# A change to a kernel

A Trainium2 kernel in raw Bass. Each change is traced through the code before it is run; then its result is given, and at the end why.

## The inputs

From the reference program:

~~~python
D_MODEL = 1024
BATCH = 1
SEQ = 256
DEPTH = 2
D_MIX = D_MODEL
GROUP_W = D_MIX // 4
HEAD_DIM = 64
GLA_HEADS = GROUP_W // HEAD_DIM
GLA_GATE_RANK = 16
GLA_GATE_NORMALIZER = 16.0
GLA_CHUNK = 64
FOX_HEADS = GROUP_W // HEAD_DIM
FOX_BLOCK = 128
SSM_HEADS = GROUP_W // HEAD_DIM
SSM_HEAD_DIM = HEAD_DIM
SSM_GROUPS = 2
SSM_STATE = 128
SSM_CONV = 4
SSM_CHUNK = 128
SSM_XBC = GROUP_W + 2 * SSM_GROUPS * SSM_STATE
SC_GROUPS = 4
SC_CONV = 3
D_FF = 2816
EPS = 1e-6
GLA_COLS = 4 * GROUP_W + GLA_GATE_RANK
FOX_COLS = 3 * GROUP_W + FOX_HEADS
SSM_COLS = GROUP_W + SSM_XBC + SSM_HEADS
SC_COLS = 3 * GROUP_W
IN_COLS = GLA_COLS + FOX_COLS + SSM_COLS + SC_COLS
NSA_HEADS = 8
NSA_KV_HEADS = 2
NSA_GROUP = NSA_HEADS // NSA_KV_HEADS
MOBA_HEADS = 8
MIX_WIDTH = (NSA_HEADS + MOBA_HEADS) * HEAD_DIM
ROT_DIM = HEAD_DIM // 4
ROPE_THETA = 500000.0
CMP_LEN = 32
CMP_STRIDE = 16
CMP_HIDDEN = 256
SLC_BLOCK = 64
SLC_TOPN = 16
WINDOW = 512
MOBA_BLOCK = 256
MOBA_TOPK = 3
def setup_inputs(seed=0):
    out = dict(first_inputs(seed))
    for name, value in second_inputs(seed + 1).items():
        if name != "x":
            out[name + "_2"] = value
    return out
def setup_inputs(seed=0):
    import zlib
    import numpy as np
    out = dict(_drawn_inputs(seed))
    spreads = {}
    factors = {'ffn1_norm': 3.231,
     'gla_b_gate': 3.86,
     'gla_norm': 8.0,
     'fox_b_forget': 2.673,
     'fox_q_norm': 6.02,
     'fox_k_norm': 7.46,
     'fox_out_norm': 4.628,
     'ssm_conv_b': 3.214,
     'ssm_norm': 4.972,
     'sc_out_norm': 5.037,
     'ffn2_norm': 5.89,
     'norm_ffn1_2': 8.0,
     'norm_mix_2': 8.0,
     'pos_ck_2': 8.0,
     'pos_cv_2': 18.985,
     'norm_ffn2_2': 8.0,
     'norm_final_2': 7.847}
    for name, (base, spread) in spreads.items():
        noise = np.random.default_rng([zlib.crc32(name.encode()), seed]).standard_normal(out[name].shape)
        drawn = base * np.exp(spread * noise) if base else spread * noise
        out[name] = jnp.asarray(drawn.astype(out[name].dtype))
    for name, factor in factors.items():
        out[name] = (out[name] * factor).astype(out[name].dtype)
    return out
~~~

## The kernel

This version passes the check below. Parts that the changes do not touch are left out, as marked.

~~~python
from contextlib import ExitStack
import numpy as np
import concourse.bass as bass
from concourse import mybir
F32 = mybir.dt.float32
F32R = mybir.dt.float32r
I32 = mybir.dt.int32
ALU = mybir.AluOpType
ACT = mybir.ActivationFunctionType
AX = mybir.AxisListType.X
P = 128
SEQ, D, FF, DEPTH = 256, 1024, 2816, 2
NT = SEQ // P
KD = D // P
GW, HD, H = 256, 64, 4
EPS = 1e-6
# ... lines 17 to 22 left out
FFN_SLOTS = 3 * STEPS
# ... lines 24 to 31 left out
N_SLOTS = DEPTH * (LAYER1 + LAYER2)
NCMP = 15
NCT = 16
MIX_W = 16640
SPARE = 8192
# ... lines 37 to 65 left out
def positions(mix):
    skips = [FFN_SLOTS + c for c in SKIPS[mix]]
    pos = [n + sum(n >= skip for skip in skips) for n in range(2 * FFN_SLOTS + mix)]
    assert pos[FFN_SLOTS + mix] % RING == 0 and (pos[-1] + 1) % RING == 0
    return pos
def columns(fields):
    at, out = 0, {}
# ... lines 73 to 84 left out
    def add(self, name, bank, by_slot=None, times=1):
# ... lines 86 to 91 left out
def ffn_turns(t, f, mixer):
# ... lines 93 to 95 left out
    end = FFN_SLOTS - 1 + f * (FFN_SLOTS + mixer)
    for T in range(NT):
        for half in range(2):
            t.add(("acc", f, T, half), 4 + 2 * T + half, by_slot=end if (T, half) == (NT - 1, 1) else None)
def out_turns(t, mixer):
    end = FFN_SLOTS + mixer - 1
    for T in range(NT):
        for half in range(2):
            t.add(("wo", T, half), 4 + 2 * T + half, by_slot=end if (T, half) == (NT - 1, 1) else None)
def first_turns():
# ... lines 106 to 109 left out
    t.add(("R", "mix"), 7)
# ... lines 111 to 127 left out
def second_turns():
# ... lines 129 to 132 left out
    t.add(("R", "mix"), 7)
# ... lines 134 to 147 left out
        for at, name, bank in ((GATES_TURNED, "gatesT", 7), (HID0_TURNED, ("hidT", 0), 7), (KC_DONE, "kc", 4), (CMP_SCORED, "cmp_s", 4),
                               (CMP_TURNED, "cmp_pt", 2), (HID1_TURNED, ("hidT", 1), 0), (VC_DONE, "vc", 1),
                               (CMP_WEIGHED, ("cmp_o", 0), 2), (CMP_WEIGHED, ("cmp_o", 1), 3)):
# ... lines 151 to 157 left out
class Layer:
    def __init__(self, l, blk):
# ... lines 160 to 164 left out
        self.deep = l + blk * DEPTH
        self.each = self.deep + 1
        self.slot0 = l * (LAYER2 if blk else LAYER1) + blk * DEPTH * LAYER1
    def bank(self, name):
        b, k, _, _ = self.turns.of[name]
        return b, self.l * self.turns.count[b] + (self.blk * DEPTH * TURNS1.count[b] + k)
    def fulls(self, name):
        b, _, k, _ = self.turns.of[name]
        return self.l * self.turns.fulls[b] + (self.blk * DEPTH * TURNS1.fulls[b] + k)
    def raw_use(self, n):
        place = self.pos[n] % RING
        per = [sum(p % RING == place for p in positions(m)) for m in (MIX1, MIX2)]
        return place, self.l * per[self.blk] + (self.blk * DEPTH * per[0] + sum(p % RING == place for p in self.pos[:n]))
# ... lines 178 to 184 left out
def build(nc, x_d, w_d, gain_d, last_gain_d, par1_d, par2_d, con_d, out_d):
    with ExitStack() as ctx:
# ... lines 187 to 193 left out
        x = sb("x", [P, NT, D])
        xs = sb("xs", [P, NT, D])
# ... lines 196 to 209 left out
        stat = sb("stat", [P, 256])
        mix = sb("mix", [P, MIX_W])
        kept = mix[:, 0:4 * SEQ].rearrange("p (s c n) -> p s c n", s=2, c=2)
# ... lines 213 to 247 left out
        def m1(name, width):
            return mix[:, M1_[name]:M1_[name] + width]
        def m2(name, width):
            return mix[:, M2_[name]:M2_[name] + width]
        s_x = [sem(f"x_loaded{half}") for half in range(2)]
        s_rest = sem("rest_of_con_loaded")
        s_con, s_par, s_gain, s_out = sem("con_loaded"), sem("par_loaded"), sem("gain_loaded"), sem("out_stored")
# ... lines 255 to 260 left out
        sq_done = sem("sq_done")
# ... lines 262 to 267 left out
        act_own, dve_own = sem("act_own"), sem("dve_own")
        sm_max = sem("sm_max")
        events = {}
        def ev(name):
            if name not in events:
                events[name] = sem(name)
            return events[name]
# ... lines 275 to 280 left out
        def wait_drained(eng, L, name):
            b, k = L.bank(name)
            eng.wait_ge(bank_read[b], k + 2)
# ... lines 284 to 287 left out
        def updated(eng, L, w, T, half):
            if w == 0:
                b, k = L.bank(("R", 0) if (T, half) == (NT - 1, 1) else ("acc", 0, T, half))
                eng.wait_ge(bank_read[b], k + 1)
            else:
                wait_drained(eng, L, ("acc", 0, T, half) if w == 1 else ("wo", T, half))
# ... lines 294 to 313 left out
            def step(self, ins):
                self.n += 1
                ins.then_inc(self.done, 1)
            def wait(self):
                self.eng.wait_ge(self.done, self.n)
            def link(self, ins):
                self.step(ins)
                self.wait()
# ... lines 322 to 325 left out
                c = (m == Q1) * 512
                return m2("qr", 1024)[:, c:c + 512]
            c = [M0, M1, M2, M3].index(m) * 512
            return m2("mr", 2048)[:, c:c + 512]
        y_sum = xs[:].rearrange("p t n -> p (t n)")[:, 0:1024]
        y_moba = xs[:].rearrange("p t n -> p (t n)")[:, 1024:2048]
        last_gain = mix[:, SPARE:SPARE + D]
        layers = [Layer(l, blk) for blk in range(2) for l in range(DEPTH)]
        behind = dict(zip(range(len(layers)), layers[1:]))
        block = ctx.enter_context(nc.Block())
        @block.sync
        def _(sp):
            def snap(value):
                return value if isinstance(value, int) else sp.snap(value)
            def load(L, n, i=0):
                place, uses = L.raw_use(n)
                slot = snap(L.slot0 + n + RING * i)
                free = snap(L.splits(L.before(n)) + RING * i)
                sp.wait_ge(split_done, free)
                sp.dma_start(raw[:, place, :], w_d[bass.ds(slot, 1)].rearrange("a p n -> (a p) n")).then_inc(s_raw[place], 16)
            def layer(l, blk):
                L = Layer(l, blk)
                mixer = MIX2 if blk else MIX1
                begun = L.deep == 0
                if begun:
                    for n in range(RING):
                        load(L, n)
                        if n < 2:
                            half = slice(n * 512, n * 512 + 512)
                            sp.dma_start(x[:, :, half], x_d[:, :, half]).then_inc(s_x[n], 16)
                with sp.Fori(0, FFN_SLOTS // RING - begun) as i:
                    for n in range(RING):
                        load(L, n, i + begun)
                row = snap(l + 0)
                done = snap(L.slot0 + RING)
                sp.wait_ge(slot_used, done)
                src, width = (par2_d, PAR2_W) if blk else (par1_d, PAR1_W)
                sp.dma_start(par[:, 0:width], src[bass.ds(row, 1)].rearrange("a p n -> (a p) n")).then_inc(s_par, 16)
                for n in range(FFN_SLOTS, FFN_SLOTS + mixer):
                    load(L, n)
                with sp.Fori(0, FFN_SLOTS // RING) as i:
                    for n in range(RING):
                        load(L, FFN_SLOTS + mixer + n, i)
                if L.deep == 2 * DEPTH - 1:
                    mixed = snap(L.slot0 + FFN_SLOTS + mixer + RING)
                    sp.wait_ge(slot_used, mixed)
                    sp.dma_start(last_gain, last_gain_d).then_inc(s_par, 16)
                row = snap(L.deep + 1)
                b, k = L.bank(("norm", 2, KD // 2 - 1))
                used = snap(k + 2)
                sp.wait_ge(bank_read[b], used)
                sp.dma_start(gain[:], gain_d[bass.ds(row, 1)].rearrange("a p n -> (a p) n")).then_inc(s_gain, 16)
            def last_uses(place):
                return (sum(p % RING == place for p in positions(MIX1)) + sum(p % RING == place for p in positions(MIX2))) * DEPTH
# ... lines 380 to 389 stand in the diff
            for place in range(RING):
                sp.wait_ge(s_raw[place], 16 * last_uses(place))
        @block.gpsimd
        def _(pool):
            def split_lo(L, n, i=0):
                place, _ = L.raw_use(n)
                pool.wait_ge(hi_done, L.slot0 + (n + 1) + RING * i)
                nc.gpsimd.tensor_tensor(wlo[:, place, :], raw[:, place, :], whi[:, place, :].bitcast(F32), ALU.subtract).then_inc(split_done, 1)
            pool.sem_inc(split_done, RING)
            for L in layers:
                mixer = MIX2 if L.blk else MIX1
                with pool.Fori(0, FFN_SLOTS // RING) as i:
                    for n in range(RING):
                        split_lo(L, n, i)
                for n in range(FFN_SLOTS, FFN_SLOTS + mixer):
                    split_lo(L, n)
                with pool.Fori(0, FFN_SLOTS // RING) as i:
                    for n in range(RING):
                        split_lo(L, FFN_SLOTS + mixer + n, i)
        @block.tensor
        def _(pe):
            def wait_slot(L, n, i=0):
                pe.wait_ge(split_done, L.splits(n) + RING * i)
            def fm_part(L, n, out, ks, w, start, stop, ready=None, wide=False):
                r = L.pos[n] % RING
                for k in ks:
                    both = turned_x(w, k)
                    if ready is not None and k % 2 == 0:
                        ready(k // 2)
                    hi, lo = whi[:, r, k * P:(k + 1) * P], wlo[:, r, k * P:(k + 1) * P]
                    if wide:
                        pe.matmul(out, hi, both.rearrange("p c n -> p (c n)"), start=start and k == 0, stop=False, skip_group_check=True)
                    else:
                        pe.matmul(out[:, 0:SEQ], hi, both[:, 0, :], start=start and k == 0, stop=False, skip_group_check=True)
                        pe.matmul(out[:, 0:SEQ], hi, both[:, 1, :], start=False, stop=False, skip_group_check=True)
                    mm = pe.matmul(out[:, 0:SEQ], lo, both[:, 0, :], start=False, stop=stop and k == KD - 1, skip_group_check=True)
                return mm
            def fm_tile(L, n, out, i=0, w=0, ready=None, midway=None, wide=False):
                wait_slot(L, n, i)
                fm_part(L, n, out, range(KD // 2), w, True, False, ready, wide)
                if midway is not None:
                    midway()
                fm_part(L, n, out, range(KD // 2, KD), w, False, True, ready, wide).then_inc(slot_used, 1)
            def head(L, w, n, first, second, wide=False):
                ready = lambda j: early_ready(pe, L, w, j)
                low, high = range(KD // 2), range(KD // 2, KD)
                wait_slot(L, n)
                fm_part(L, n, first, low, w, True, False, ready, wide)
                x_turned(L, w, 1)
                wait_slot(L, n + 1)
                fm_part(L, n + 1, second, low, w, wide, False, None, wide)
                fm_part(L, n, first, high, w, False, True, ready, wide).then_inc(slot_used, 1)
                fm_part(L, n + 1, second, high, w, False, True, None, wide).then_inc(slot_used, 1)
            def root_spread(L, w, name):
                out = claim(pe, L, name)
                pe.wait_ge(ev("root_ready"), 3 * L.deep + w + 1)
                for T in range(NT):
                    mm = pe.matmul(out[:, T * P:(T + 1) * P], stat[:, T:T + 1].to_broadcast([P, P]), ident, start=(T == 0), stop=True,
# ... lines 448 to 466 left out
            def acc_part(L, n, ahi, alo, acc, half, T, first, last):
                r = L.pos[n] % RING
                o = (claim(pe, L, acc(T, half)) if first else psum(L, acc(T, half)))[:]
# ... lines 470 to 473 left out
                if last and (T, half) != (NT - 1, 1):
                    full(L, acc(T, half), mm)
                return mm
            def acc_slot(L, n, ahi, alo, acc, first=False, i=0):
                wait_slot(L, n, i)
                for half in range(2):
                    for T in range(NT):
                        mm = acc_part(L, n, ahi, alo, acc, half, T, first, False)
                mm.then_inc(slot_used, 1)
            def tail(L, slots, acc, next_norm):
                last = slots[-1][0]
                for half in range(2):
                    for n, ahi, alo, inputs_ready in slots:
# ... lines 487 to 489 left out
                        for T in range(NT):
                            mm = acc_part(L, n, ahi, alo, acc, half, T, False, n == last)
# ... lines 492 to 495 left out
            def last_tail(L, slots, acc):
                last = slots[-1][0]
                for n, ahi, alo, inputs_ready in slots:
                    inputs_ready()
                    wait_slot(L, n)
                    for half in range(2):
                        acc_part(L, n, ahi, alo, acc, half, 0, False, n == last)
                for half in range(2):
                    for n, ahi, alo, _ in slots:
                        mm = acc_part(L, n, ahi, alo, acc, half, NT - 1, False, n == last)
# ... lines 506 to 519 left out
            def ffn(L, f, next_norm):
                base = f * (FFN_SLOTS + (MIX2 if L.blk else MIX1))
                steps0 = (2 * L.deep + f) * STEPS
                accs = lambda T, half: ("acc", f, T, half)
# ... lines 524 to 556 left out
            half_rows = lambda h: slice(HD * h, HD * h + HD)
# ... lines 558 to 578 left out
            def early_tile(L, c, n, out):
                if c in (2, 3):
                    fm_tile(L, n, out, w=1, midway=(lambda: root_spread(L, 1, ("R", "mix"))) if c == 2 else None)
                else:
                    fm_tile(L, n, out, ready=(lambda j: wait_drained(pe, L, ("norm", 1, j))) if c == 4 else None)
            def first_mixer(L):
# ... lines 585 to 594 left out
                def gate_logits():
                    out = claim(pe, L, "gla_z")
                    pe.wait_ge(s_par, 16 * L.deep + 16)
# ... lines 598 to 621 left out
                def segments(heads):
# ... lines 623 to 627 left out
                    for h in heads:
                        rows = slice(32 * h, 32 * h + 4)
                        pe.matmul(out[h][:, 0:SEQ], DL[rows, 0:P], DR[rows, :], start=False, stop=False, skip_group_check=True)
                    for h in heads:
                        rows = slice(32 * h, 32 * h + 4)
# ... lines 633 to 659 left out
                def pair_scores(t):
# ... lines 661 to 666 left out
                    for T, cols in ((0, slice(0, P)), (1, slice(P, 3 * P))):
                        for e in range(2):
                            rows = half_rows(e)
                            pe.matmul(out[e][:, cols], fT[rows, 0, t, T * P:(T + 1) * P], fT[rows, 1, t, 0:(T + 1) * P], start=False, stop=False, skip_group_check=True)
                    for T, cols in ((0, slice(0, P)), (1, slice(P, 3 * P))):
                        for e in range(2):
                            h = 2 * t + e
                            rows = slice(32 * h, 32 * h + 4)
                            mm = pe.matmul(out[e][:, cols], FL[rows, T * P:(T + 1) * P], FR[rows, 0:(T + 1) * P], start=False, stop=(T == 1), skip_group_check=True)
# ... lines 676 to 700 left out
                def gla_scores():
                    out = [claim(pe, L, f"gla_att{e}") for e in range(2)]
                    wait_drained(pe, L, ("ip", GQ))
                    for T in range(NT):
                        for t in range(2):
                            c, tok = (2 * T + t) * P, slice(t * SEQ + T * P, t * SEQ + (T + 1) * P)
# ... lines 707 to 745 left out
                for c in range(2, MIX1):
# ... lines 747 to 777 left out
                    if c == 18:
                        for i, name in enumerate(("fox_rq", "fox_rk")):
# ... lines 780 to 810 left out
            def second_mixer(L):
# ... lines 812 to 822 left out
                def compress(c, s, n, out):
# ... lines 824 to 827 left out
                    for k in range(NCT // CMP_SLOTS):
                        step = s * (NCT // CMP_SLOTS) + k
                        hi, lo = whi[:, r, k * 256:(k + 1) * 256], wlo[:, r, k * 256:(k + 1) * 256]
                        block = slice((c * NCT + step) * 2 * NCMP, (c * NCT + step + 1) * 2 * NCMP)
# ... lines 832 to 840 left out
                def pair_scores(p):
# ... lines 842 to 853 left out
                    for h in range(2):
                        rows = slice(HD * h, HD * h + HD)
                        pe.matmul(out[h][:, 0:P], q[rows, 0:P], k[rows, 0:P], start=False, stop=False, skip_group_check=True)
                    for h in range(2):
                        rows = slice(HD * h, HD * h + HD)
# ... lines 859 to 933 left out
                for c in range(2, MIX2):
# ... lines 935 to 960 left out
                    if c == KC_DONE:
                        pe.wait_ge(s_par, 16 * L.deep + 16)
# ... lines 963 to 975 left out
            for at, L in enumerate(layers):
# ... lines 977 to 980 left out
        def _(act):
# ... lines 982 to 986 left out
            def squares(L, w, half):
                for T in range(NT):
                    updated(act, L, w, T, half)
                    h = slice(half * 512, half * 512 + 512)
                    c = P + NT * half + T
                    nc.scalar.activation(xs[:, T, h], x[:, T, h], ACT.Square, scale=D ** -0.5,
                                     accum_out=stat[:, c:c + 1]).then_inc(sq_done, 1)
            def upper_x(L, w, half):
                for j in (2 * half, 2 * half + 1):
                    wait_full(act, L, ("norm", w, j))
                    for c in range(2):
                        k = 2 * j + c
                        nc.scalar.activation(turned_x(w, k)[:, 0, :], psum(L, ("norm", w, j))[:, c * SEQ:(c + 1) * SEQ], ACT.Copy,
                                             scale=gain_of(L, w, k)).then_inc(thi_done, 1)
# ... lines 1001 to 1019 left out
            def normalised(L):
                root_kept(L, ("R", "mix"))
# ... lines 1022 to 1032 left out
                def step(s, j, between, behind, i=0, at=None):
                    c = s * SEQ if at is None else at
                    act.wait_ge(rooted_done, steps0 + (j + 1) + 2 * i)
                    nc.scalar.activation(kept[:, s, 0, :], tiles[s][:, 0, 0:SEQ], ACT.Silu).then_inc(sg_done, 1)
                    for n in between:
                        split_hi(L, base + n, i)
                    act.wait_ge(hf_done, steps0 + (j + 1) + 2 * i)
                    nc.scalar.copy(hhi[:, c:c + SEQ], tiles[s][:, 1, 0:SEQ]).then_inc(hhi_done, 1)
                    for n in behind:
                        split_hi(L, base + n, i)
# ... lines 1043 to 1056 left out
            def first_mixer(L, own):
                xbcs = m1("xbcs", 6 * SEQ).rearrange("p (t n) -> p t n", t=6)
                def take(name, dst, src, func=ACT.Copy):
# ... lines 1060 to 1066 left out
                def with_squares(name, copy, square, done, source, scale=1.0):
                    wait_full(act, L, name)
                    nc.scalar.activation(square, source, ACT.Square).then_inc(done, 1)
                    drained(L, name, nc.scalar.activation(copy, source, ACT.Copy, scale=scale))
# ... lines 1071 to 1073 left out
                def pair_exps(t):
                    act.wait_ge(sm_max, L.l * 2 + (t + 1))
                    for e in range(2):
                        S, pr = psum(L, ("s", t, e)), m1("P", 1536)[:, (2 * t + e) * 384:(2 * t + e + 1) * 384]
                        for T, cols in ((0, slice(0, P)), (1, slice(P, 3 * P))):
                            f = T * 4 + t * 2 + e
                            ins = nc.scalar.activation(pr[:, cols], S[:, cols], ACT.Exp, bias=m1("nm", 8)[:, f:f + 1], accum_out=m1("rowsum", 8)[:, f:f + 1])
# ... lines 1081 to 1084 left out
                act.wait_ge(s_par, 16 * L.deep + 16)
                normalised(L)
                for c in range(MIX1):
# ... lines 1088 to 1119 left out
                    if c == 30:
                        wait_full(act, L, "gla_o")
                        nc.scalar.activation(m1("sq", 1024)[:, 0:512], psum(L, "gla_o")[:], ACT.Square).then_inc(ev("gla_squares"), 1)
# ... lines 1123 to 1135 left out
                    if c == 14:
                        wait_drained(act, L, "gla_z")
                        gb = m1("gates", 1536)[:, 1024:1536]
                        nc.scalar.activation(m1("eb", 512), gb, ACT.Exp, scale=-1.0 / 16)
                        nc.scalar.activation(m1("enb", 512), gb, ACT.Exp, scale=1.0 / 16).then_inc(ev("gla_exp"), 1)
                    if c in SCORED1:
                        pair_exps(SCORED1[c])
                    if c == 23:
                        wait_drained(act, L, "ssd_y")
                        nc.scalar.activation(m1("sq", 1024)[:, 0:512], m1("Y", 1536)[:, 0:512], ACT.Square).then_inc(ev("ssd_squares"), 1)
                    if c == 30:
                        wait_drained(act, L, ("ip", DB))
                        nc.scalar.activation(m1("sq", 1024)[:, 512:1024], m1("dy", 512), ACT.Square).then_inc(ev("sc_squares"), 1)
# ... lines 1149 to 1152 left out
            def second_mixer(L, own):
# ... lines 1154 to 1157 left out
                def taken(m):
# ... lines 1159 to 1170 left out
                    elif m == GATES:
                        drained(L, ("ip", m), nc.scalar.activation(m2("gex", SEQ)[0:HD, :], out[0:HD, 0:SEQ], ACT.Exp, scale=-1.0))
                    else:
                        drained(L, ("ip", m), nc.scalar.copy(keep[m], out[:]))
                def pair_exps(p):
                    act.wait_ge(sm_max, DEPTH * 2 + L.l * PAIRS + (p + 1))
                    for h in range(2):
                        S = psum(L, ("s", p, h))
                        pr = m2("P", 1536)[:, (p % 2 * 2 + h) * 384:(p % 2 * 2 + h + 1) * 384]
                        for T, cols in ((0, slice(0, P)), (1, slice(P, 3 * P))):
                            f = p % 2 * 4 + T * 2 + h
                            ins = nc.scalar.activation(pr[:, cols], S[:, cols], ACT.Exp, bias=m2("nm", 8)[:, f:f + 1],
                                                       accum_out=m2("rowsum", 8)[:, f:f + 1])
# ... lines 1184 to 1186 left out
                def hidden_exp(c):
                    act.wait_ge(ev(f"gelu_in{c}"), L.one)
                    part = lambda ap: ap.rearrange("p (t n) -> p t n", n=32)[:, :, 0:2 * NCMP]
                    nc.scalar.activation(part(psum(L, ("hidT", c))[:, 128:192]), part(m2("hu", 128)[:, c * 64:c * 64 + 64]), ACT.Exp,
                                         scale=-2.0 * 0.044715 * (2.0 / np.pi) ** 0.5).then_inc(ev(f"gelu_e{c}"), 1)
                for c in range(MIX2):
                    if c - 1 in WEIGHED:
                        p = WEIGHED[c - 1]
                        wait_full(act, L, ("o", p))
                        nc.scalar.copy(m2("R", 256), psum(L, ("o", p))[:, SEQ:2 * SEQ]).then_inc(ev("r_copied"), 1)
                    for m in TAKEN.get(c, ()):
                        taken(m)
                    if c >= AHEAD:
                        split_hi(L, FFN_SLOTS + c + AHEAD)
                    if c in SCORED:
                        pair_exps(SCORED[c])
                    if c in (12, 13):
                        b = c - 12
                        act.wait_ge(ev(f"blk{b}"), L.one)
                        nc.scalar.copy(hhi[:, b * 480:(b + 1) * 480], m2("blk", 960)[:, b * 480:(b + 1) * 480]).then_inc(ev(f"blk_hi{b}"), 1)
                    if c - 1 == HID0_TURNED:
                        hidden_exp(0)
                    if c - 1 == HID1_TURNED:
                        hidden_exp(1)
                    if c - 1 == CMP_SCORED:
                        wait_drained(act, L, "cmp_s")
                        nc.scalar.activation(m2("cs", 256), m2("cs", 256), ACT.Exp, scale=SCALE).then_inc(ev("cmp_exp"), 1)
                    if c - 1 == CMP_TURNED:
                        wait_full(act, L, "cmp_pt")
                        drained(L, "cmp_pt", nc.scalar.copy(m2("cpT", 256), psum(L, "cmp_pt")[:, 0:256]))
                    if c == 28:
                        act.wait_ge(slot_used, L.slot0 + (FFN_SLOTS + LAST[MV1] + 1 + RING))
                        wait_drained(act, L, ("o", 9))
                        upper(0, 4, y_moba[:, 0:512])
                    if c == 30:
                        wait_drained(act, L, ("o", 11))
                        upper(1, 6, y_moba[:, 512:1024])
                    if c - 1 == CMP_WEIGHED:
                        for j in range(2):
                            act.wait_ge(ev("y_summed"), L.l * 2 + (j + 1))
                            upper(2 + j, 2 * j, psum(L, ("cmp_o", j))[:])
            nc.scalar.dma_start(ident, con_d[:, 0:P]).then_inc(s_con, 16)
            nc.scalar.dma_start(gain[:], gain_d[0]).then_inc(s_gain, 16)
            nc.scalar.preload_act_table_set("silu_and_others")
            split_hi(layers[0], 0)
            own = Own(act, act_own)
            for at, L in enumerate(layers):
                mixer = MIX2 if L.blk else MIX1
                norm(L, 0, (1, 2, 3) if at == 0 else (AHEAD - 1,))
                ffn(L, 0)
                norm(L, 1, (FFN_SLOTS + AHEAD - 1,))
                (first_mixer, second_mixer)[L.blk](L, own)
                nc.scalar.preload_act_table_set("silu_and_others")
                norm(L, 2, ())
                ffn(L, 1, at not in behind)
            for T in range(NT):
                for half in range(2):
# ... lines 1244 to 1253 stand in the diff
                v, vh, t = (sums[:, c:c + n] for c in (32, 64, 96))
                own.step(dve.tensor_scalar(v, sums[:, 0:n], 1.0 / count, EPS, ALU.mult, ALU.add))
                own.step(dve.tensor_scalar(vh, sums[:, 0:n], -0.5 / count, -0.5 * EPS, ALU.mult, ALU.add))
                own.wait()
                own.link(dve.tensor_scalar(t.bitcast(I32), v.bitcast(I32), 1, None, ALU.logical_shift_right))
                own.link(dve.tensor_scalar(out.bitcast(I32), t.bitcast(I32), -1.0, float(0x5f3759df), ALU.mult, ALU.add))
                for step in range(3):
                    own.link(dve.tensor_tensor(t, vh, out, ALU.mult))
                    own.link(dve.tensor_tensor(t, t, out, ALU.mult))
                    if step < 2 or after is None:
                        ins = dve.scalar_tensor_tensor(out, t, 1.5, out, ALU.add, ALU.mult)
                    else:
                        own.link(dve.scalar_tensor_tensor(v, t, 1.5, out, ALU.add, ALU.mult))
                        ins = dve.tensor_tensor(out, v, after, ALU.mult)
                    if step < 2:
                        own.link(ins)
                return ins
            def roots(own, squares_done, ready):
                dve.wait_ge(sq_done, squares_done)
                zero, v, t, vh = (bank[7][:, 2 * i:2 * i + NT] for i in range(4))
                y = stat[:, 0:NT]
                own.link(dve.memset(zero, 0.0))
                for T in range(NT):
                    own.step(dve.scalar_tensor_tensor(v[:, T:T + 1], zero[:, 0:1], stat[:, P + T:P + T + 1], stat[:, P + NT + T:P + NT + T + 1],
                                                      ALU.add, ALU.add))
                own.wait()
                own.link(dve.tensor_scalar(v, v, EPS, None, ALU.add))
                own.step(dve.tensor_scalar(vh, v, -0.5, None, ALU.mult))
                own.link(dve.tensor_scalar(t.bitcast(I32), v.bitcast(I32), 1, None, ALU.logical_shift_right))
                own.link(dve.tensor_scalar(y.bitcast(I32), t.bitcast(I32), -1.0, float(0x5f3759df), ALU.mult, ALU.add))
                for step in range(3):
                    own.link(dve.tensor_tensor(t, vh, y, ALU.mult))
                    own.link(dve.tensor_tensor(t, t, y, ALU.mult))
                    if step < 2:
                        own.link(dve.scalar_tensor_tensor(y, t, 1.5, y, ALU.add, ALU.mult))
                dve.scalar_tensor_tensor(y, t, 1.5, y, ALU.add, ALU.mult).then_inc(ready, 1)
            def lower_x(L, w, half):
                for j in (2 * half, 2 * half + 1):
                    dve.wait_ge(thi_done, 28 * L.deep + ((0, 8, 20)[w] + 2 * j + 2))
                    for c in range(2):
                        k = 2 * j + c
                        xhi, xlo = (turned_x(w, k)[:, i, :] for i in range(2))
                        ins = dve.scalar_tensor_tensor(xlo, psum(L, ("norm", w, j))[:, c * SEQ:(c + 1) * SEQ], gain_of(L, w, k),
                                                       xhi.bitcast(F32), ALU.mult, ALU.subtract)
                    if w == 1:
                        ins.then_inc(ev("early_lower"), 1)
                    else:
                        drained(L, ("norm", w, j), ins)
            def add_to_x(L, name, factor, half, tiles=range(NT)):
                for T in tiles:
                    wait_full(dve, L, name(T, half))
                    part = x[:, T, half * 512:(half + 1) * 512]
                    drained(L, name(T, half), dve.scalar_tensor_tensor(part, psum(L, name(T, half))[:], factor, part, ALU.mult, ALU.add))
            def norm(L, own, w, added=None):
                for half in range(2):
                    if added is not None:
                        add_to_x(*added, half)
                    lower_x(L, w, half)
                roots(own, L.deep * (6 * NT) + (w + 1) * 2 * NT, ev("root_ready"))
            def normalised(L):
                wait_drained(dve, L, ("R", "mix"))
# ... lines 1315 to 1335 left out
                def step(s, j, up, i=0, at=None, wide=True):
                    c = s * SEQ if at is None else at
                    both, gate, h = tiles[s][:, :, 0:SEQ], kept[:, s, 0, :], tiles[s][:, 1, 0:SEQ]
                    if wide:
                        dve.wait_ge(lower_done, (2 * L.deep + f) * (STEPS - 1) + (j + 1) + 2 * i)
                        dve.tensor_tensor(both, both, kept[:, s], ALU.add).then_inc(summed, 1)
                        dve.wait_ge(summed, (2 * L.deep + f) * (STEPS - 1) + (j + 1) + 2 * i)
                    else:
                        dve.wait_ge(slot_used, L.slot0 + (base + up + 1 + RING) + RING * i)
                    if j == 0:
                        wait_drained(dve, L, ("R", f))
                    dve.tensor_tensor(both, both, root[:].unsqueeze(1).to_broadcast([P, 2, SEQ]), ALU.mult).then_inc(rooted_done, 1)
                    dve.wait_ge(sg_done, steps0 + (j + 1) + 2 * i)
                    dve.tensor_tensor(h, gate, h, ALU.mult).then_inc(hf_done, 1)
                    dve.wait_ge(hhi_done, steps0 + (j + 1) + 2 * i)
                    dve.tensor_tensor(hlo[:, c:c + SEQ], h, hhi[:, c:c + SEQ].bitcast(F32), ALU.subtract).then_inc(bank_read[2 * s + 1], 1)
# ... lines 1352 to 1365 left out
            def convolve(own, dst, src, weights, taps):
                for k in reversed(range(taps)):
                    back = taps - 1 - k
                    for t, d in enumerate(dst):
# ... lines 1370 to 1381 left out
            def first_mixer(L, own):
# ... lines 1383 to 1386 left out
                dve.wait_ge(s_par, 16 * L.deep + 16)
# ... lines 1388 to 1437 left out
                def rows_ended():
# ... lines 1439 to 1443 left out
                    for i, name in enumerate(("FR", "DL", "DR", "FL")):
# ... lines 1445 to 1456 left out
                def decayed(h):
                    g, part = h // 2, slice(h * 384, (h + 1) * 384)
# ... lines 1459 to 1464 left out
                def normal(name, i):
                    wait_full(dve, L, name)
                    gain_of_head = p1(("fqg", "fkg")[i])
                    part = slice(i * 512, (i + 1) * 512)
# ... lines 1469 to 1498 left out
                def scaled(b):
                    wait_full(dve, L, f"{b}_r")
                    out = psum(L, f"{b}_r")
                    for t in range(2):
                        part, g = slice(t * SEQ, (t + 1) * SEQ), GAIN_AT[b] + t
# ... lines 1504 to 1537 left out
                for c in range(MIX1):
# ... lines 1539 to 1591 left out
                    if c == 28:
# ... lines 1593 to 1597 left out
                        acc = m1("fT", 1024)[:, 512:1024]
                        drained(L, ("ip", DV), convolve(own, [acc[:, t * SEQ:(t + 1) * SEQ] for t in range(2)], [out[:, t * SEQ:(t + 1) * SEQ] for t in range(2)],
# ... lines 1600 to 1622 left out
            def second_mixer(L, own):
                two = lambda ap: ap.rearrange("p (t n) -> p t n", t=2)
                dve.wait_ge(s_par, 16 * L.deep + 16)
# ... lines 1626 to 1640 left out
                def pair_kept(p):
                    kind, r = pair_of(p)
                    f = slice(p % 2 * 4, p % 2 * 4 + 4)
# ... lines 1644 to 1694 left out
                def block_remainders(c):
                    dve.wait_ge(ev(f"blk_hi{c}"), L.one)
                    part = slice(c * 480, (c + 1) * 480)
# ... lines 1698 to 1729 left out
                for c in range(MIX2):
# ... lines 1731 to 1757 left out
                    if c - 1 == HID1_TURNED:
                        gelu(1)
                    if c - 1 == KC_DONE:
                        wait_full(dve, L, "kc")
                        drained(L, "kc", dve.tensor_tensor(m2("kc", 32).rearrange("p (g n) -> p g n", g=2)[:, :, 0:NCMP],
                                                           psum(L, "kc")[:, 0:2 * NCMP].rearrange("p (g n) -> p g n", g=2),
                                                           bc(c_("half").unsqueeze(2), [P, 2, NCMP]), ALU.mult))
                    if c - 1 == CMP_SCORED:
                        wait_full(dve, L, "cmp_s")
                        s3 = psum(L, "cmp_s")[:, 0:256].rearrange("p (g n) -> p g n", n=16)
                        own.link(dve.tensor_reduce(cmx, s3, AX, ALU.max))
                        own.link(dve.tensor_scalar(cmx, cmx, NEG / 10, None, ALU.max))
                        drained(L, "cmp_s", dve.tensor_tensor(cs.rearrange("p (g n) -> p g n", n=16), s3, bc(cmx.unsqueeze(2), [P, 16, 16]), ALU.subtract))
                    if c - 2 == CMP_SCORED:
                        dve.wait_ge(ev("cmp_exp"), L.one)
                        own.link(dve.tensor_reduce(csum, cs.rearrange("p (g n) -> p g n", n=16), AX, ALU.add))
                        own.link(dve.tensor_scalar(csum, csum, 1.0, None, ALU.max))
                        own.link(dve.reciprocal(csum, csum))
                        by_head = lambda ap: ap.rearrange("p (t r g) -> p t r g", t=NT, r=4)
                        own.link(dve.tensor_tensor(by_head(cfac), by_head(csum), g4[:, :, 0:8].rearrange("p t (g r) -> p t r g", g=2), ALU.mult))
                        c3 = cs.rearrange("p (g n) -> p g n", n=16)
                        dve.tensor_tensor(c3, c3, bc(cfac.unsqueeze(2), [P, 16, 16]), ALU.mult).then_inc(ev("cmp_probs"), 1)
                    if c in (20, 22):
                        wait_drained(dve, L, ("o", 7))
                        at = slice((c - 20) * 256, (c - 20) * 256 + 512)
                        own.step(dve.tensor_tensor(y_sum[:, at], y_sum[:, at], m2("ywin", 1024)[:, at], ALU.add))
                    if c == 28:
                        remainders_of_y(0, 4, y_moba[:, 0:512]).then_inc(ev("y_split"), 1)
                    if c == 30:
                        remainders_of_y(1, 6, y_moba[:, 512:1024]).then_inc(ev("y_split"), 1)
                    if c - 1 == VC_DONE:
                        wait_full(dve, L, "vc")
                        drained(L, "vc", dve.tensor_tensor(m2("vcd", 512).rearrange("p (g n) -> p g n", g=8), bc(psum(L, "vc")[:, 0:HD].unsqueeze(1), [P, 8, HD]),
                                                           bc(c_("own").unsqueeze(2), [P, 8, HD]), ALU.mult))
                    if c - 1 == CMP_WEIGHED:
                        for j in range(2):
                            wait_full(dve, L, ("cmp_o", j))
                            own.wait()
                            out = psum(L, ("cmp_o", j))
                            dve.tensor_tensor(out[:], out[:], y_sum[:, j * 512:(j + 1) * 512], ALU.add).then_inc(ev("y_summed"), 1)
                        for j in range(2):
                            out = psum(L, ("cmp_o", j))
                            drained(L, ("cmp_o", j), remainders_of_y(2 + j, 2 * j, out[:]))
            dve.memset(ones[:], 1.0).then_inc(ones_set, 1)
            for b in range(8):
                dve.sem_inc(bank_read[b], 1)
            dve.wait_ge(s_con, 16)
            own = Own(dve, dve_own)
            norm(layers[0], own, 0)
            for at, L in enumerate(layers):
                ffn(L, 0)
                norm(L, own, 1, (L, lambda T, half: ("acc", 0, T, half), 0.5))
                (first_mixer, second_mixer)[L.blk](L, own)
                norm(L, own, 2, (L, lambda T, half: ("wo", T, half), 1.0))
                ffn(L, 1)
# ... lines 1813 to 1840 stand in the diff
        con[:, CON[name][0]:CON[name][1]] = value
    p, c = np.arange(P)[:, None], np.arange(P)[None, :]
    put("ident", p == c)
    put("negq", np.where(c <= p, 0, NEG))
    put("negT", np.where(c >= p, 0, NEG))
    put("glam", (c >= p) & (c // HD == p // HD))
    put("greset", np.arange(2 * SEQ)[None, :] % HD != 0)
    sel = np.zeros((P, 9), np.float32)
    e = [np.arange(P) % 32 == i for i in range(4)]
    sel[:, 0] = np.where(e[0] | e[1], -1, 1)
    for at, picks in ((1, ((0, 0, 1), (1, -1, 0))), (3, ((2, 0, 1), (3, -1, 0))), (5, ((2, 1, 0), (3, 0, 1))), (7, ((0, 1, 0), (1, 0, 1)))):
        for row, factor, shift in picks:
            sel[e[row], at], sel[e[row], at + 1] = factor, shift
    put("sel", sel)
    put("half", p // HD == np.arange(2)[None, :])
    put("own", p // 16 == np.arange(8)[None, :])
    n, T = np.arange(16)[None, None, None, :], np.arange(NT)[None, :, None, None]
    seen = np.broadcast_to((n < NCMP) & (16 * n + 31 <= T * P + p[:, :, None, None]), (P, NT, 8, 16))
    put("cmpmask", np.where(seen, 0, NEG).reshape(P, 256))
    inv_freq = np.power(np.float32(500000.0), -(np.arange(0, 16, 2, dtype=np.float32) / np.float32(16)))
    angle = np.arange(SEQ, dtype=np.float32)[:, None] * inv_freq[None, :]
    cos, sin, turn = np.ones((P, SEQ), np.float32), np.zeros((P, SEQ), np.float32), np.zeros((P, P), np.float32)
    for q in range(P):
        d = q % HD
        if d < 16:
            cos[q], sin[q] = np.cos(angle[:, d % 8]), np.sin(angle[:, d % 8])
            turn[q + 8 if d < 8 else q - 8, q] = -1 if d < 8 else 1
    put("ropeC", np.concatenate([SCALE * cos, cos], axis=1))
    put("ropeS", np.concatenate([SCALE * sin, sin], axis=1))
    put("ropeR", turn)
    return con
def rows_tiles(w):
    return w.reshape(-1, P, w.shape[1]).transpose(1, 0, 2)
def fm_slot(w):
    return rows_tiles(w).reshape(P, -1)
def tm_slots(w):
    return [rows_tiles(w[half * 512:(half + 1) * 512]).reshape(P, -1) for half in range(2)]
def ffn_slots(gate, up, down):
    out = []
    for i in range(STEPS):
        out += [fm_slot(gate[:, i * P:(i + 1) * P]), fm_slot(up[:, i * P:(i + 1) * P])]
        if 1 <= i < STEPS - 2:
            out.append(down[(i - 1) * P:i * P])
    return out + [down[i * P:(i + 1) * P] for i in range(STEPS - 3, STEPS)]
def scattered(columns):
    out = np.zeros((D, P), np.float32)
    for at, col in columns:
        out[:, at:at + col.shape[1]] = col
    return out
def first_mixer_slots(w_in, w_out):
    names = ["a_q", "a_k", "a_v", "a_g", "a_lr", "b_q", "b_k", "b_v", "b_f", "c_z", "c_xbc", "c_dt", "d_b", "d_c", "d_v"]
    widths = [GW] * 4 + [16] + [GW] * 3 + [H] + [GW, 3 * GW, H] + [GW] * 3
    part = dict(zip(names, np.split(w_in, np.cumsum(widths)[:-1], axis=1)))
    fm = lambda w: [fm_slot(w[:, 0:P]), fm_slot(w[:, P:2 * P])]
    rows = []
# ... lines 1896 to 1905 left out
def second_mixer_slots(w_in, w_ck1, w_cv1, w_out):
    q, kv, gates, moba = np.split(w_in, [512, 1280, 1304], axis=1)
    q = q.reshape(D, 2, 4, HD)
    k_cmp, v_cmp, k_slc, v_slc, k_win, v_win = (kv[:, i * P:(i + 1) * P] for i in range(6))
    fm = lambda w: fm_slot(np.ascontiguousarray(w))
    by_branch = gates.reshape(D, 8, 3).transpose(0, 2, 1).reshape(D, 24)
    heads = [fm(q[:, :, r].reshape(D, P)) for r in range(4)]
# ... lines 1913 to 1921 left out
def stream(a):
    out = []
    for l in range(DEPTH):
# ... lines 1925 to 1927 left out
    for l in range(DEPTH):
# ... lines 1929 to 1964 left out
def kernel(**inputs):
# ... lines 1966 to 1968 left out
    gains = [a[n][l] for l in range(DEPTH) for n in ("ffn1_norm", "mix_norm", "ffn2_norm")]
    gains += [a[n][l] for l in range(DEPTH) for n in ("norm_ffn1_2", "norm_mix_2", "norm_ffn2_2")]
    arrays = {
        "x": np.ascontiguousarray(a["x"][0].reshape(NT, P, D).transpose(1, 0, 2)),
        "w": stream(a),
        "gain": np.concatenate([np.stack(gains).reshape(2 * DEPTH, 3 * KD, P).transpose(0, 2, 1),
                                np.zeros((1, P, 3 * KD), np.float32)]),
        "last_gain": np.ascontiguousarray(replicated(a["norm_final_2"])),
        "par1": np.stack([first_parameters(a, l) for l in range(DEPTH)]),
        "par2": np.stack([second_parameters(a, l) for l in range(DEPTH)]),
# ... lines 1979 to 1982 left out
    out_d = nc.dram_tensor("out_0_dram", (P, NT, D), F32, kind="ExternalOutput").ap()
    build(nc, *args, out_d)
    result = run_bass_kernel_spmd(nc, [{f"in_{n}_dram": v for n, v in arrays.items()}], core_ids=[0])
    return np.asarray(result.results[0]["out_0_dram"]).transpose(1, 0, 2).reshape(1, SEQ, D)
~~~

## The check

Each version is built for the chip and then run in the instruction-level simulator with its race detector on. The run must end, and the outputs must be finite and agree with the reference within bounds. A version can fail by a data race, a semaphore race, a deadlock, NaN or inf, wrong values, a read of memory that it has not written, or a refusal by the build. The simulator fills memory that was never written with NaN and refuses most reads of bytes that still belong to an earlier tile. The race detector takes semaphore waits and drains, with what follows from them, as order. Queue order serves between TensorE's matmuls and transposes, except in the row-tile case below; on another engine it does not order a compute instruction's write after an earlier compute instruction's read, whatever the distance. It also counts as data races, when nothing orders them, two engines on one PSUM bank and 32-partition quadrant, reads included; two matmuls from different row tiles of one tiling mode into one bank and quadrant; and two Pool instructions in which different Q7 cores both read or both write the same 16 partitions, the cores being counted from each operand's start partition. A wait on an engine's compute instruction covers its earlier compute instructions. Most reads of SBUF or PSUM bytes last written under another tensor's name are refused, padding included.

## Change 1, to the kernel above

~~~diff
--- before.py
+++ after.py
@@ -380,10 +380,10 @@
             for blk in range(2):
                 for l in range(DEPTH):
                     layer(l, blk)
-            for T in range(NT):
+            for at, T in enumerate(reversed(range(NT))):
                 for half in range(2):
                     cols = slice(half * 512, half * 512 + 512)
-                    sp.wait_ge(ev(("left_ready", "right_ready")[half]), T + 1)
+                    sp.wait_ge(ev(("left_ready", "right_ready")[half]), at + 1)
                     sp.dma_start(out_d[:, T, cols], xs[:, T, cols]).then_inc(s_out, 16)
             sp.wait_ge(s_out, 2 * NT * 16)
             sp.wait_ge(s_gain, 16 * (2 * DEPTH + 1))
@@ -1244,10 +1244,10 @@
                     end = layers[-1]
                     wait_drained(act, end, ("acc", 1, T, half))
                     h, c = slice(half * 512, half * 512 + 512), P + NT * half + T
-                    nc.scalar.activation(xs[:, T, h], x[:, T, h], ACT.Square, scale=D ** -0.5, accum_out=stat[:, c:c + 1]).then_inc(sq_done, 1)
-                act.wait_ge(ev("last_root"), T + 1)
-                cols = slice(512, D)
-                nc.scalar.activation(xs[:, T, cols], xs[:, T, cols], ACT.Copy, scale=stat[:, T:T + 1]).then_inc(ev("right_ready"), 1)
+                    nc.scalar.activation(mix[:, 4096:4608], x[:, T, h], ACT.Square, scale=D ** -0.5, accum_out=stat[:, c:c + 1]).then_inc(sq_done, 1)
+            act.wait_ge(ev("last_root"), 1)
+            for T in reversed(range(NT)):
+                nc.scalar.activation(xs[:, T, 512:D], xs[:, T, 512:D], ACT.Copy, scale=stat[:, T:T + 1]).then_inc(ev("right_ready"), 1)
         @block.vector
         def _(dve):
             def inverse_root(own, out, sums, n, count, after=None):
@@ -1813,28 +1813,32 @@
                 if at in behind:
                     norm(behind[at], own, 0, (L, lambda T, half: ("acc", 1, T, half), 0.5))
             end = layers[-1]
+            dve.wait_ge(s_par, 16 * 2 * DEPTH + 16)
+            acc = lambda T, half: ("acc", 1, T, half)
             for T in range(NT):
                 for half in range(2):
-                    add_to_x(end, lambda T, half: ("acc", 1, T, half), 0.5, half, (T,))
-                dve.wait_ge(s_par, 16 * 2 * DEPTH + 16)
-                for half in range(2):
-                    dve.wait_ge(sq_done, 2 * DEPTH * 6 * NT + 2 * T + half + 1)
-                    cols = slice(half * 512, half * 512 + 512)
-                    own.step(dve.tensor_tensor(xs[:, T, cols], x[:, T, cols], last_gain[:, cols], ALU.mult))
-                v, t, vh = (stat[:, 8 * i + 8:8 * i + 9] for i in range(3))
-                y = stat[:, T:T + 1]
-                own.link(dve.scalar_tensor_tensor(v, stat[:, P + T:P + T + 1], EPS, stat[:, P + NT + T:P + NT + T + 1], ALU.add, ALU.add))
-                own.step(dve.tensor_scalar(vh, v, -0.5, None, ALU.mult))
-                own.link(dve.tensor_scalar(t.bitcast(I32), v.bitcast(I32), 1, None, ALU.logical_shift_right))
-                own.link(dve.tensor_scalar(y.bitcast(I32), t.bitcast(I32), -1.0, float(0x5f3759df), ALU.mult, ALU.add))
-                for step in range(3):
-                    own.link(dve.scalar_tensor_tensor(t, y, vh, y, ALU.mult, ALU.mult))
-                    if step < 2:
-                        own.link(dve.scalar_tensor_tensor(y, t, 1.5, y, ALU.add, ALU.mult))
-                dve.scalar_tensor_tensor(y, t, 1.5, y, ALU.add, ALU.mult).then_inc(ev("last_root"), 1)
-                dve.wait_ge(ev("last_root"), T + 1)
-                cols = slice(0, 512)
-                dve.tensor_scalar(xs[:, T, cols], xs[:, T, cols], y, None, ALU.mult).then_inc(ev("left_ready"), 1)
+                    add_to_x(end, acc, 0.5, half, (T,))
+                    if T == NT - 1:
+                        cols = slice(half * 512, half * 512 + 512)
+                        own.step(dve.tensor_tensor(xs[:, T, cols], x[:, T, cols], last_gain[:, cols], ALU.mult))
+                if T == 0:
+                    own.step(dve.tensor_tensor(xs[:, T, :], x[:, T, :], last_gain, ALU.mult))
+            dve.wait_ge(sq_done, 2 * DEPTH * 6 * NT + 2 * NT)
+            v, t, vh = (stat[:, 8 * i + 8:8 * i + 8 + NT] for i in range(3))
+            y = stat[:, 0:NT]
+            own.link(dve.scalar_tensor_tensor(v, stat[:, P:P + NT], EPS, stat[:, P + NT:P + 2 * NT], ALU.add, ALU.add))
+            own.step(dve.tensor_scalar(vh, v, -0.5, None, ALU.mult))
+            own.link(dve.tensor_scalar(t.bitcast(I32), v.bitcast(I32), 1, None, ALU.logical_shift_right))
+            own.link(dve.tensor_scalar(y.bitcast(I32), t.bitcast(I32), -1.0, float(0x5f3759df), ALU.mult, ALU.add))
+            for step in range(3):
+                own.link(dve.tensor_tensor(t, y, vh, ALU.mult))
+                own.link(dve.tensor_tensor(t, t, y, ALU.mult))
+                if step < 2:
+                    own.link(dve.scalar_tensor_tensor(y, t, 1.5, y, ALU.add, ALU.mult))
+            dve.scalar_tensor_tensor(y, t, 1.5, y, ALU.add, ALU.mult).then_inc(ev("last_root"), 1)
+            dve.wait_ge(ev("last_root"), 1)
+            for T in reversed(range(NT)):
+                dve.tensor_scalar(xs[:, T, 0:512], xs[:, T, 0:512], stat[:, T:T + 1], None, ALU.mult).then_inc(ev("left_ready"), 1)
 def constants():
     con = np.zeros((P, CON_W), np.float32)
     def put(name, value):
~~~

### Trace

1. The diff, hunk by hunk.
 - Sync queue: the output loop runs T = 1, 0 and waits `left_ready`/`right_ready` at `at + 1`. It touches `xs`, `out_d`, `s_out`.
 - ACT tail: the four Squares now write `mix[:, 4096:4608]` instead of `xs[:, T, h]`, with accumulators at `stat` columns 128 to 131. One wait `last_root >= 1` replaces two, and the Copies run T = 1, 0.
 - DVE tail: the `s_par` wait moves ahead of the adds. The gain product no longer follows a `sq_done` wait. For T = 0 it is one instruction 1024 wide, for T = 1 two instructions 512 wide.
 - DVE root: one computation on `[P, 2]` slices of `stat` replaces two on `[P, 1]`. Its fused `t` becomes two linked products. `last_root` is raised once. The left halves are scaled T = 1, then T = 0.

2. Output order. At at=0, T=1, Sync waits `left_ready >= 1`, and the first DVE scaling is also T=1. At at=1, T=0, it waits for 2, the second scaling. `right_ready` behaves the same on ACT. Each event has a single producer engine. Four stores give `s_out` = 64 = `2 * NT * 16`. Closed by `for T in reversed(range(NT))` in both producers.

3. Could the moved `s_par` wait deadlock? The value is 16*4+16 = 80: four parameter loads and one `last_gain` load. The last load waits on `slot_used` at `L.slot0 + FFN_SLOTS + mixer + RING`, a PE count from the end of the last mixer. The last FFN's DVE half is already issued by `ffn(L, 1)`, ahead of this wait. The weight loads before that DMA depend on splits and PE use, not on the final adds. ACT's Squares wait for the adds, but nothing before the `last_gain` load needs a Square of this tail. No cycle appears.

4. `sq_done` count. `roots` expects `L.deep * 12 + (w + 1) * 4`, so the twelve norms give 48. The new wait is 2*2*6*2 + 4 = 52, met by the fourth final Square. The wait precedes the first read of `stat[:, P:P + NT]`. Columns are `P + NT * half + T`: half 0 at 128, 129 and half 1 at 130, 131. The two operands pair the halves of T=0 and of T=1. Correct.

5. Root arithmetic. `v`, `t`, `vh` are columns 8:10, 16:18, 24:26, and `y` is 0:2, all disjoint. `v` = sum + EPS and `vh` = -v/2. `own.link` on `t` also waits for `vh`, since it waits for the full `self.n`. Each iteration is t = y*vh, t = t*y, y = (t + 1.5)*y, the Newton step for an inverse root. The last one raises `last_root`, followed by `dve.wait_ge(ev("last_root"), 1)`. Values and order hold.

6. The scratch `mix[:, 4096:4608]`. Does it overlap live data? `kept` is columns 0 to 1023 and `last_gain` is 8192 to 9215, so both are clear. Mixer users of that area lie before the last FFN, and each Square waits for an accumulator drained after it. Nothing reads the Square output.
 A second question is the four writes to one place. Square (0,0) writes it and Square (0,1) writes it again. Between them stands `wait_drained(act, end, ("acc", 1, T, half))`, met by DVE's add. That add waits only on PE, so no wait covers the first Square's completion. On each distinct `xs` region of the earlier version this overlap did not exist. Whether two ACT writes in queue order count as a race is not settled by the stated rule, which is explicit only for a write after an earlier read. Left as a possible fault.

7. `xs` written by DVE without a `sq_done` wait. Does an older ACT write remain open? The last earlier `xs` Squares belong to norm w=2 of the last layer. `roots` for that norm did `dve.wait_ge(sq_done, squares_done)`, and the tail Squares no longer write `xs`. Closed by that wait.

8. The gain product's other input, `x`. The producer is inside `add_to_x`: `drained(L, name(T, half), dve.scalar_tensor_tensor(part, psum(...)[:], factor, part, ALU.mult, ALU.add))` with `part = x[:, T, half * 512:(half + 1) * 512]`. DVE issue order for T=0 is:
 - wait_full acc(0,0); add writes x[:, 0, 0:512]
 - wait_full acc(0,1); add writes x[:, 0, 512:1024]
 - `own.step(dve.tensor_tensor(xs[:, T, :], x[:, T, :], last_gain, ALU.mult))` reads x[:, 0, 0:1024]
 Is there any wait between the second add and this read? None is printed. `own.step` only does `self.n += 1` and `ins.then_inc`. It waits for nothing, before or after.

9. Could `drained` hide a wait? Its body is left out. It is called as `drained(L, name, ins)` with no engine, by ACT and DVE code alike, and takes a built instruction. `wait_drained` and `wait_full` are passed `dve` or `act` explicitly. Its visible role is the `bank_read` increment that `wait_drained` consumes. The printed lines show no wait on the adding engine.

10. What ordered this in the earlier version? `dve.wait_ge(sq_done, 2 * DEPTH * 6 * NT + 2 * T + half + 1)` stood between add and product. ACT's Square of that piece follows `wait_drained(... ("acc", 1, T, half))`, so the Square followed the add's completion, and DVE's wait on the Square covered the add. The diff moves the only `sq_done` wait behind both T trips. The path from add to product is gone.

11. Does DVE queue order serve? The check takes waits and drains as order and grants queue order only between TensorE instructions. The Trainium skill's VectorE page states that the pipeline flush after an instruction does not make a same-engine read after write safe: a following `tensor_copy` of the tail of a just-written tile saw the last ≈32 bf16 columns stale, and a semaphore cured it. This read follows its writer directly, at columns 512 to 1023 of T=0.

12. T=1, the last trip. Half 0: add writes x[:, 1, 0:512], product reads the same 512 columns at once. Half 1: `wait_full` for acc(1,1), add, product on 512:1024. That `wait_full` concerns PE and sits before the add, so both pairs are as exposed as T=0. The later `own.link` covers the products but comes after their reads.

13. Remaining accesses. ACT's Copy reads `xs[:, T, 512:D]` after `last_root >= 1`, which follows the waited products. DVE scales only columns 0:512, so the two engines stay disjoint. Operands are SBUF with equal 128-partition starts, and one fp32 product 1024 wide is legal for VectorE. The diff adds no PSUM bank.

14. Weighing. Counts, values and the deadlock question close. The certain fault is the read of `x` straight after DVE's add, first met at T=0 columns 512 to 1023, on every schedule. The repeated ACT scratch write is a second, less certain ordering fault of the same class. The race detector is expected to report a data race on `x` in SBUF.

Verdict before the run: it fails with a data race (chance of passing: 6 in 100).

### Result

The version failed with a data race.

~~~text
RaceCondition: Single-core race (core 0)
READ(x) without proper synchronization with prior op WRITE(x) which is DVE instruction #1752, but this READ is only synchronized with DVE instructions through #1751.
Prior Instruction I-14055 : DVE TensorScalarPtr wait:S[bank_full4]>=50 out=[dt.float32@x_set:[[2048, 128], [1, 512]]] in=[dt.float32@twin2_set:[[1024, 128], [1, 512]], 0.5, dt.float32@x_set:[[2048, 128], [1, 512]]] op0=AluOpType.mult reverse0=False op1=AluOpType.add reverse1=False apply_transpose=False is_tensor_scalar_addr=False is_scalar_tensor_tensor=True is_tensor_tensor_scan=False negate_second_output=False  update:S[bank_read4]++1
Current Instruction I-14058 : DVE TensorTensor out=[dt.float32@xs_set:[[2048, 128], [1, 1024]]] in=[dt.float32@x_set:[[2048, 128], [1, 1024]], dt.float32@mix_set+8192:[[16640, 128], [1, 1024]]] op=AluOpType.mult  update:S[dve_own]++1
~~~

## Trying a fix

Step 8 found it: I-14055, DVE #1752, is the `acc(0, 0)` add raising `bank_read4`; I-14058 is the 1024-wide product, synchronized through #1751. Each add needs its own `bank_read` wait; step 12's pairs likewise. Step 6's repeated scratch write needs an ACT `sq_done` wait.

~~~diff
--- before.py
+++ after.py
@@ -1245,4 +1245,5 @@
                     wait_drained(act, end, ("acc", 1, T, half))
                     h, c = slice(half * 512, half * 512 + 512), P + NT * half + T
+                    act.wait_ge(sq_done, 2 * DEPTH * 6 * NT + 2 * T + half)
                     nc.scalar.activation(mix[:, 4096:4608], x[:, T, h], ACT.Square, scale=D ** -0.5, accum_out=stat[:, c:c + 1]).then_inc(sq_done, 1)
             act.wait_ge(ev("last_root"), 1)
@@ -1819,4 +1820,5 @@
                 for half in range(2):
                     add_to_x(end, acc, 0.5, half, (T,))
+                    wait_drained(dve, end, acc(T, half))
                     if T == NT - 1:
                         cols = slice(half * 512, half * 512 + 512)
~~~

DVE now waits for the same `bank_read` counts that ACT already uses, so every product follows its add. The ACT waits ask for 48, 49, 50 and 51, each reached by the Squares before it, so the scratch writes are ordered and no cycle forms. No tensor, count or increment is added. What remains is a left-out user of `mix[:, 4096:4608]` or another hidden ordering fault, which looks unlikely. Chance of passing: 91 in 100.

The patched version passed the check.

The run confirms that both hunks together pass; the patched version was not run on a chip. The patch cures the fault. "Each add needs its own `bank_read` wait" is false at T=0: the wait after half 1 also covers half 0's add. "needs an ACT `sq_done` wait" is unproven, as no run tested that hunk alone. Given up are the overlaps between T=0's adds and between consecutive Squares.

## Why change 1 failed

The deciding rule is the check's: DVE queue order is not order, only waits and drains are. `own.step` increments and never waits.

In the passing kernel, `dve.wait_ge(sq_done, 2 * DEPTH * 6 * NT + 2 * T + half + 1)` protected the product, because ACT's Square follows `wait_drained` on the add.

The Trainium skill's VectorE page says that the flush does not make a same-engine read after write safe, but its measured stale cases are narrow, and one intervening DVE op removes them. The named pair has the half 1 add between. Harm on a chip is unsettled.

The trace in hindsight. The forecast before the run was right. Steps 8 and 10 decided it. Step 14 is false in "first met at T=0 columns 512 to 1023": the message names the half 0 add, columns 0 to 511. Step 9 rested on the left-out body of `drained`; the result settles that it gave the read no order after the add.

Step 6's possible second fault, four Squares writing `mix[:, 4096:4608]`, is not settled. The first run stopped at the other pair, and the patched version orders those writes, so whether the check would have refused them unordered was not run.

To carry over. When a wait on another engine's result is moved or merged, check whether it also ordered this engine's own earlier write before its next read. On an engine other than TensorE, look for a wait or a drain before the read that covers each such write; one wait can cover several earlier writes.
